# A change to a kernel

A Trainium2 kernel in Tile. Each change is traced through the code before it is run; then its result is given, and at the end why.

## The inputs

From the reference program:

~~~python
D_MODEL = 2048
BATCH = 1
SEQ = 1024
DEPTH = 1
D_MIX = D_MODEL
D_A = D_MIX // 2
CHUNK = 128
A_GROUPS = 8
A_GROUP_W = D_A // A_GROUPS
D_B = D_MIX - D_A
HEAD_DIM = 64
N_Q_HEADS = D_B // HEAD_DIM
N_KV_HEADS = 4
Q_PER_KV = N_Q_HEADS // N_KV_HEADS
D_KV = N_KV_HEADS * HEAD_DIM
WINDOW = 128
BLOCK = WINDOW
ROPE_THETA = 10000.0
NORM_EPS = 1e-5
SPLIT_SIZES = (D_A, D_A, D_A, D_B, D_KV, D_KV, D_B)
D_IN = sum(SPLIT_SIZES)
kernel_name = "hymba_gmlp_swa_sink_adaln"
_first_inputs = setup_inputs
_narrow_inputs = setup_inputs
~~~

The reference program's inputs, by name, type and shape:

~~~text
x: float32 [1, 1024, 2048]
c: float32 [1, 2048]
w_ada: float32 [1, 2048, 6144]
b_ada: float32 [1, 6144]
norm_g: float32 [1, 2048]
w_in: float32 [1, 2048, 5632]
ln_v_g: float32 [1, 1024]
ln_v_b: float32 [1, 1024]
w_spatial: float32 [1, 8, 128, 128]
b_spatial: float32 [1, 8, 128]
sinks: float32 [1, 16]
w_out: float32 [1, 2048, 2048]
w_ada_final: float32 [2048, 4096]
b_ada_final: float32 [4096]
final_norm_g: float32 [2048]
~~~

## The kernel

This version passes the check below.

~~~python
from collections import deque
from contextlib import ExitStack, nullcontext
import numpy as np
import concourse.bass as bass
import concourse.tile as tile
from concourse import mybir
from concourse._compat import with_exitstack
F32 = mybir.dt.float32
F32R = mybir.dt.float32r
AF = mybir.ActivationFunctionType
ALU = mybir.AluOpType
P = 128
D = 2048
S = 1024
HALF = 512
KT = D // P
EPS = 1e-5
NEG = -1e30
NF = 14
NR = 40
GROUPS = ["u0", "u1", "kv", "q0", "q1", "va0", "va1", "zb0", "zb1", "za0", "za1"]
GI = {g: i for i, g in enumerate(GROUPS)}
ADA = {"scale": 0, "shift": 1, "gate": 2, "scale_f": 3, "shift_f": 4}
C_G, C_B, C_FG, C_LG, C_LB, NCOL = 0, 16, 96, 112, 120, 128
def R(t):
    return t.bitcast(F32R)
@with_exitstack
def hybrid_layer(ctx: ExitStack, tc: tile.TileContext, A, out):
    nc = tc.nc
    sp, act, dve, pool, pe = nc.sync, nc.scalar, nc.vector, nc.gpsimd, nc.tensor
    sb = ctx.enter_context(tc.tile_pool(name="sb", bufs=1))
    psum = ctx.enter_context(tc.tile_pool(name="psum", bufs=1, space=bass.MemoryType.PSUM))
    dram = ctx.enter_context(tc.tile_pool(name="dram", bufs=1, space=bass.MemoryType.DRAM))
    def st(shape, name):
        return sb.tile(shape, F32, tag=name, name=name)
    smalls, turn = {}, {}
    def sm(w, tag, bufs=4, p=P):
        i = turn.get(tag, 0)
        turn[tag] = i + 1
        key = (tag, i % bufs)
        if key not in smalls:
            smalls[key] = st([p, w], f"{tag}_s{i}")
        return smalls[key]
    banks8 = {t: [psum.tile([P, 512], F32, tag=f"{t}{i}", name=f"{t}{i}") for i in range(4)] for t in ("mm", "att")}
    def four(tag):
        return banks8[tag]
    sc_bank, pt_bank, pv_bank = banks8["att"][:2], banks8["att"][2], banks8["att"][3]
    cols = st([P, NCOL], "cols")
    cb = st([P, D], "cb")
    ident = st([P, P], "ident")
    mask = st([P, 256], "mask")
    ones = st([P, P], "ones")
    tril = st([P, P], "tril")
    snk = st([P, 16], "snk")
    nsnk = st([P, 16], "nsnk")
    mhalf = st([P, 4], "mhalf")
    scale_c = st([P, KT], "scale_c")
    shift_c = st([P, KT], "shift_c")
    gate_c = st([P, KT], "gate_c")
    scf_c = st([P, KT], "scf_c")
    shf_c = st([P, KT], "shf_c")
    corr = st([P, 16], "corr")
    corr2 = st([P, 8], "corr2")
    rx = [st([P, 4], f"rx{h}") for h in range(2)]
    ssx = st([P, 8], "ssx")
    w_raw = [st([P, 2, 512], f"wr{i}") for i in range(3)]
    w_hi = [st([P, 512], f"wh{i}") for i in range(3)]
    w_lo = [st([P, 512], f"wl{i}") for i in range(3)]
    ring = [st([P, 1024], f"ring{i}") for i in range(3)]
    K1 = [st([P, 640], f"k1_{j}") for j in range(4)]
    K2 = [st([P, 640], f"k2_{j}") for j in range(4)]
    V = [st([P, 4, P], f"v{j}") for j in range(5)]
    Y = [st([P, 2, 512], f"y{j}") for j in range(8)]
    F = [st([P, 512], f"t{i}") for i in range(NF)]
    free = deque(F)
    free_r = deque(st([P, 512], f"r{i}") for i in range(NR))
    cs, pring, tt, zz, misc = F[0:2], F[2:5], F[5:9], F[9:13], F[13]
    def al():
        return free.popleft()
    def fr(*ts):
        free.extend(ts)
    def alr():
        return free_r.popleft()
    def frr(*ts):
        free_r.extend(ts)
    rows_d = dram.tile([5, KT, P], F32, name="rows_d")
    raws = list(w_raw)
    nw = [0, 0]
    lo_pool = [False]
    ahead = [False]
    def boost():
        return tc.high_priority() if ahead[0] else nullcontext()
    def chunk(src):
        r = raws[nw[0] % len(raws)]
        nw[0] += 1
        with boost():
            if nw[0] < 3:
                for i in range(2):
                    sp.dma_start(out=r[:, i, :], in_=src[:, i, :])
            else:
                sp.dma_start(out=r, in_=src)
        return r
    def split_w(r, kk, keep=None, on_pool=False):
        i = nw[1] % 3
        nw[1] += 1
        with boost():
            if keep is not None:
                act.activation(R(keep[:, :256]), r[:, kk, 256:], AF.Copy)
                dve.tensor_tensor(R(keep[:, 256:512]), r[:, kk, 256:], keep[:, :256], op=ALU.subtract)
                act.activation(R(w_hi[i][:, :256]), r[:, kk, :256], AF.Copy)
                dve.tensor_tensor(R(w_lo[i][:, :256]), r[:, kk, :256], w_hi[i][:, :256], op=ALU.subtract)
                return R(w_hi[i]), R(w_lo[i])
            act.activation(R(w_hi[i]), r[:, kk, :], AF.Copy)
            (pool if on_pool else dve).tensor_tensor(R(w_lo[i]), r[:, kk, :], w_hi[i], op=ALU.subtract)
        return R(w_hi[i]), R(w_lo[i])
    nr = [0]
    rings = list(ring)
    def next_ring():
        i = nr[0]
        nr[0] += 1
        return rings[i % len(rings)]
    def mod_col(kind, kt, dst, cuts=(1, 1)):
        acc = C_B + 16 * ADA[kind] + kt
        prev = cols[:, acc:acc + 1]
        for hf in range(2):
            t, n = next_ring(), 1024 // cuts[hf]
            sp.dma_start(out=t, in_=A["ada"][ADA[kind], kt][:, hf * 1024:hf * 1024 + 1024])
            for i in range(cuts[hf]):
                o = dst if hf and i == cuts[1] - 1 else sm(1, "pc")
                w = t[:, n * i:n * i + n]
                c0 = hf * 1024 + n * i
                dve.tensor_tensor_reduce(w, w, cb[:, c0:c0 + n], scale=1.0, scalar=prev,
                                         op0=ALU.mult, op1=ALU.add, accum_out=o)
                prev = o
            yield
    def x_stat(t):
        for hf in range(2):
            r = next_ring()
            sp.dma_start(out=r, in_=A["xn"][4 + t][:, hf * 1024:hf * 1024 + 1024])
            act.activation(r, r, AF.Square, accum_out=ssx[:, 2 * t + hf:2 * t + hf + 1])
            yield
    def rstd_cols(dst, ss, n):
        dve.tensor_scalar(ss, ss, 1.0 / n, EPS, op0=ALU.mult, op1=ALU.add)
        pool.tensor_tensor(dst, ss, mhalf[:, :dst.shape[1]], op=ALU.pow)
    def spread(cols_, b, dst, dg):
        for t in range(4):
            dve.tensor_scalar(dg[:, t * P:t * P + P], ident, cols_[:, t:t + 1], None, op0=ALU.mult)
        for t in range(4):
            pe.matmul(b[:, t * P:t * P + P], lhsT=ones, rhs=dg[:, t * P:t * P + P], start=True, stop=True)
        act.activation(dst, b, AF.Copy)
    def to_row(i, c):
        pe.transpose(pv_bank[:KT, :P], c, ident)
        t = sm(P, "row", bufs=1, p=KT)
        act.activation(t, pv_bank[:KT, :P], AF.Copy)
        sp.dma_start(out=rows_d[i], in_=t)
    def load_row(i, pc, t):
        src = rows_d[i].rearrange("k p -> (k p)")[pc * 512:pc * 512 + 512]
        sp.dma_start(out=t, in_=src.partition_broadcast(P))
        return t
    def mm3(o, lh, ll, rh, rl, first, last):
        pe.matmul(o, lhsT=lh, rhs=rh, start=first, stop=False)
        pe.matmul(o, lhsT=lh, rhs=rl, start=False, stop=False)
        pe.matmul(o, lhsT=ll, rhs=rh, start=False, stop=last)
    Hh, Hl = [None] * KT, [None] * KT
    def feature_major(ps, c, W, kt):
        w = slice(c * P, c * P + P)
        mm3(ps, W[0][:, w], W[1][:, w], R(Hh[kt]), R(Hl[kt]), kt == 0, kt == KT - 1)
    def token_major(ps, t, W, kt, w, opens=True, closes=True):
        tk = slice(t * P, t * P + P)
        mm3(ps, R(Hh[kt])[:, tk], R(Hl[kt])[:, tk], W[0][:, w], W[1][:, w], opens and kt == 0, closes and kt == KT - 1)
    def kt_step(g, banks, W, kt):
        if g == "kv":
            for c in range(2):
                feature_major(banks[c], c, W, kt)
            for t in range(4):
                token_major(banks[2 + t // 2][:, (t % 2) * 256:(t % 2) * 256 + 256], t, W, kt, slice(256, 512),
                            t % 2 == 0, t % 2 == 1)
        elif g in ("va0", "va1"):
            for t in range(4):
                token_major(banks[t], t, W, kt, slice(0, 512))
        else:
            for c in range(4):
                feature_major(banks[c], c, W, kt)
    bg = deque()
    def soon():
        return tc.high_priority(600)
    side = []
    credit = [0.0, 0.0]
    def tick():
        credit[0] += credit[1]
        while credit[0] >= 1 and side:
            credit[0] -= 1
            try:
                next(side[0])
                settle()
            except StopIteration:
                side.pop(0)
    def drain():
        while side:
            credit[0] = 1
            tick()
    def background(n):
        while n > 0 and bg:
            try:
                next(bg[0])
                n -= 1
            except StopIteration:
                bg.popleft()
    def project(gs, tags, per_kt=None, bgn=None, after_kt=None, pool_lo=(), steps=None):
        banks = {g: four(t) for g, t in zip(gs, tags)}
        raw = {}
        for kt, g in steps or [(kt, g) for kt in range(KT) for g in gs]:
            if g == gs[0] and per_kt is not None:
                per_kt(kt)
            if (g, kt // 2) not in raw:
                raw[g, kt // 2] = chunk(A["win"][GI[g], kt // 2])
            W = split_w(raw[g, kt // 2], kt % 2, on_pool=lo_pool[0] or (g in pool_lo and kt > 1))
            kt_step(g, banks[g], W, kt)
            if g == gs[-1]:
                if after_kt is not None:
                    after_kt(kt)
                tick()
                if bgn and kt % 2:
                    background(bgn[kt // 2 % len(bgn)])
        return banks
    def grab(dst, ps):
        with tc.high_priority():
            act.activation(dst, ps, AF.Copy)
    def rope(X1, X2, ta, tb, cos, sin):
        dve.tensor_tensor(ta, X1, cos, op=ALU.mult)
        pool.tensor_tensor(tb, X2, sin, op=ALU.mult)
        dve.tensor_tensor(ta, ta, tb, op=ALU.subtract)
        dve.tensor_tensor(tb, X1, sin, op=ALU.mult)
        pool.tensor_tensor(X2, X2, cos, op=ALU.mult)
        dve.tensor_tensor(X2, X2, tb, op=ALU.add)
        act.activation(R(X1), ta, AF.Copy)
        dve.tensor_tensor(R(ta), ta, X1, op=ALU.subtract)
        act.activation(R(tb), X2, AF.Copy)
        dve.tensor_tensor(R(X2), X2, tb, op=ALU.subtract)
        return X1, tb, ta, X2
    def k_stack(parts, j):
        h1, h2, l1, l2 = parts
        rs = slice(32 * j, 32 * j + 32)
        for k, (a, b) in ((K1[j], (h1, h2)), (K2[j], (l1, l2))):
            for r, s in enumerate((a, b, a, b)):
                sp.dma_start(out=k[32 * r:32 * r + 32, P:], in_=s[rs])
    def q_stack(parts, pair):
        Q = [alr() for _ in range(2)]
        for i in range(2):
            hh = 2 * pair + i
            for r, s in enumerate(parts):
                sp.dma_start(out=Q[i][32 * r:32 * r + 32], in_=s[32 * hh:32 * hh + 32])
        return Q
    def v_stage(ps):
        for t in range(4):
            src = ps[t // 2][:, (t % 2) * 256:(t % 2) * 256 + 256].rearrange("p (k d) -> p k d", k=4)
            v = V[1 + t]
            act.activation(R(v[:, :, 0:64]), src, AF.Copy)
            dve.tensor_tensor(R(v[:, :, 64:128]), src, v[:, :, 0:64], op=ALU.subtract)
    def scores(h, kv, pair, n, Q):
        i0 = turn.get("sc", 0)
        turn["sc"] = i0 + 1
        h0 = 4 * kv + 2 * pair
        sps, p = sc_bank[i0 % 2], pring[i0 % len(pring)]
        lo = P if h == 0 and n == 0 else 0
        mk = mask[:, lo:]
        nm, d2, e2, r2 = sm(2, "nm"), sm(2, "d2"), sm(2, "e2"), sm(2, "r2")
        ps = [p[:, 256 * i + lo:256 * i + 256] for i in range(2)]
        os = [sps[:, 256 * i + lo:256 * i + 256] for i in range(2)]
        ks = slice(n * P + lo, n * P + 256)
        for i in range(2):
            q = R(Q[i])[:, n * P:n * P + P]
            pe.matmul(os[i], lhsT=q, rhs=R(K1[kv])[:, ks], start=True, stop=False)
            pe.matmul(os[i], lhsT=q, rhs=R(K2[kv])[:, ks], start=False, stop=True)
        with soon():
            for i in range(2):
                dve.tensor_tensor_reduce(ps[i], os[i], mk, scale=-0.125, scalar=nsnk[:, h0 + i:h0 + i + 1],
                                         op0=ALU.add, op1=ALU.min, accum_out=nm[:, i:i + 1])
            dve.tensor_tensor(e2, snk[:, h0:h0 + 2], nm, op=ALU.add)
            for i in range(2):
                act.activation(ps[i], ps[i], AF.Exp, bias=nm[:, i:i + 1], scale=-1.0, accum_out=d2[:, i:i + 1])
            act.activation(e2, e2, AF.Exp)
            dve.tensor_tensor(d2, d2, e2, op=ALU.add)
            dve.reciprocal(r2, d2)
            act.activation(ps[0], ps[0], AF.Copy, scale=r2[:, 0:1])
            dve.tensor_tensor(ps[1], ps[1], r2[:, 1:2].broadcast_to((P, 256 - lo)), op=ALU.mult)
        return p, lo // P
    def probs_t(p, j0):
        for j in range(j0, 2):
            for i in range(2):
                c = 256 * j + P * i
                pe.transpose(pt_bank[:, c:c + P], p[:, 256 * i + P * j:256 * i + P * j + P], ident)
        ph, pl = alr(), alr()
        with soon():
            w = slice(256 * j0, 512)
            act.activation(R(ph[:, w]), pt_bank[:, w], AF.Copy)
            dve.tensor_tensor(R(pl[:, w]), pt_bank[:, w], ph[:, w], op=ALU.subtract)
        return ph, pl, j0
    def values(kv, pair, n, ph, pl, j0):
        pv = pv_bank
        for j in range(j0, 2):
            v = R(V[n + j])[:, kv, :]
            pe.matmul(pv[:, :256], lhsT=v, rhs=R(ph)[:, 256 * j:256 * j + 256], start=j == j0, stop=False)
            pe.matmul(pv[:, :256], lhsT=v, rhs=R(pl)[:, 256 * j:256 * j + 256], start=False, stop=j == 1)
        frr(ph, pl)
        y = Y[4 + kv][:, pair, n * P:n * P + P]
        tmp = sm(P, "av", bufs=2)
        with soon():
            act.activation(tmp[:64], pv[64:, :P], AF.Copy)
            act.activation(tmp[64:], pv[:64, P:256], AF.Copy)
            dve.tensor_tensor(y[:64], pv[:64, :P], tmp[:64], op=ALU.add)
            dve.tensor_tensor(y[64:], pv[64:, P:256], tmp[64:], op=ALU.add)
    def x_pair(kv):
        return Y[4 + kv][:, 0, :], Y[4 + kv][:, 1, :]
    def tpair(i):
        return tt[2 * (i % 2)], tt[2 * (i % 2) + 1]
    Qs, parts = {}, {}
    def rope_q(kv):
        parts[kv] = rope(*x_pair(kv), *tpair(kv), *cs)
    def stack(kv, pair):
        Qs[kv, pair] = q_stack(parts[kv], pair)
    done = [0]
    def attention(h):
        units = [(kv, pair, n) for kv in range(4) for pair in range(2) for n in range(4)]
        p, pt = {}, {}
        for s_ in range(len(units) + 3):
            if 0 <= s_ - 2 < len(units):
                pt[s_ - 2] = probs_t(*p.pop(s_ - 2))
            if 0 <= s_ - 3:
                values(*units[s_ - 3], *pt.pop(s_ - 3))
                done[0] = s_ - 2
            if s_ < len(units):
                kv, pair, n = units[s_]
                p[s_] = scores(h, kv, pair, n, Qs[kv, pair])
                if n == 3:
                    frr(*Qs.pop((kv, pair)))
                    if kv < 3:
                        stack(kv + 1, pair)
                if pair == 0 and n == 2 and kv < 3:
                    rope_q(kv + 1)
            yield
    spat_d = dram.tile([2, P, 1024], F32, name="spat_d")
    def prep_spatial(h):
        wsp, rg = ring[:2]
        if h:
            sp.dma_start(out=wsp, in_=spat_d[0])
            sp.dma_start(out=rg, in_=spat_d[1])
            return wsp, rg
        sp.dma_start(out=wsp.rearrange("p (g t) -> p g t", g=8), in_=A["wsT"])
        sp.dma_start(out=rg, in_=A["bs"].rearrange("g t -> (g t)").partition_broadcast(P))
        dve.tensor_tensor(wsp.rearrange("p (g t) -> p g t", g=8), wsp.rearrange("p (g t) -> p g t", g=8),
                          tril.unsqueeze(1).broadcast_to((P, 8, P)), op=ALU.mult)
        for q in range(2):
            b = sc_bank[q]
            for i in range(4):
                pe.matmul(b[:, i * P:i * P + P], lhsT=ones, rhs=wsp[:, (4 * q + i) * P:(4 * q + i + 1) * P], start=True, stop=True)
            for i in range(4):
                g = 4 * q + i
                ri = rg[:, g * P:g * P + P]
                dve.scalar_tensor_tensor(ri, b[:, i * P:i * P + P], cols[:, C_LB + g:C_LB + g + 1], ri, op0=ALU.mult, op1=ALU.add)
        sp.dma_start(out=spat_d[0], in_=wsp)
        sp.dma_start(out=spat_d[1], in_=rg)
        return wsp, rg
    def norm_v(h):
        assert not waiting
        if h == 0:
            for i in range(2):
                load_row(4, i, zz[i])
        for t in range(4):
            va = [Y[t][:, i, :] for i in range(2)]
            if h == 0:
                for i in range(2):
                    dve.scalar_tensor_tensor(va[i], va[i], rx[0][:, t:t + 1], zz[i], op0=ALU.mult, op1=ALU.add)
                yield
            stt, mv, rs = sm(12, "bst"), sm(2, "mv"), sm(1, "rs")
            for i in range(2):
                dve.bn_stats(stt[:, 6 * i:6 * i + 6], va[i])
            dve.bn_aggr(mv, stt.rearrange("p (a b) -> p a b", a=2))
            dve.tensor_scalar(mv[:, 1:2], mv[:, 1:2], EPS, None, op0=ALU.add)
            pool.tensor_tensor(rs, mv[:, 1:2], mhalf[:, :1], op=ALU.pow)
            yield
            for i in range(2):
                dve.tensor_scalar(va[i], va[i], mv[:, 0:1], rs, op0=ALU.subtract, op1=ALU.mult)
            yield
    S_ = cs + pring + tt[:3]
    def spatial(wsp, rg):
        for g in range(8):
            b = banks8["att"][g % 4]
            for t in range(4):
                pe.matmul(b[:, t * P:t * P + P], lhsT=Y[t][:, g // 4, (g % 4) * P:(g % 4) * P + P],
                          rhs=wsp[:, g * P:g * P + P], start=True, stop=True)
            dve.scalar_tensor_tensor(S_[g].rearrange("p (a b) -> p a b", a=4), b.rearrange("p (a b) -> p a b", a=4),
                                     cols[:, C_LG + g:C_LG + g + 1],
                                     rg[:, g * P:g * P + P].unsqueeze(1).broadcast_to((P, 4, P)),
                                     op0=ALU.mult, op1=ALU.add)
            if g % 2:
                yield
    waiting = []
    def z_mul(base):
        for c in range(4):
            y = Y[base + c // 2][:, c % 2, :]
            pool.tensor_tensor(y, y, zz[c], op=ALU.mult)
    def settle():
        while waiting and done[0] >= waiting[0][1]:
            z_mul(waiting.pop(0)[0])
    def silu_gate(ps, base, need=0):
        for c in range(4):
            with tc.high_priority():
                act.activation(zz[c], ps[c], AF.Silu)
        waiting.append((base, need))
        settle()
    def u_gate(ps, base, s):
        for c in range(4):
            grab(Y[base + c // 2][:, c % 2, :], ps[c])
        for c in range(4):
            y = Y[base + c // 2][:, c % 2, :]
            dve.tensor_tensor(y, y, s[c], op=ALU.mult)
    def build_h(kt, x, rb):
        sh = shift_c[:, kt:kt + 1]
        dve.scalar_tensor_tensor(x, x, scale_c[:, kt:kt + 1], rb, op0=ALU.mult, op1=ALU.mult)
        act.activation(R(Hh[kt]), x, AF.Identity, bias=sh)
        dve.scalar_tensor_tensor(R(Hl[kt]), x, sh, Hh[kt], op0=ALU.add, op1=ALU.subtract)
    ORDER = [4, 5, 6, 7, 0, 1, 2, 3]
    def split_y(js):
        for j in js:
            for i in range(2):
                a, b = alr(), alr()
                act.activation(R(a), Y[j][:, i, :], AF.Copy)
                dve.tensor_tensor(R(b), Y[j][:, i, :], a, op=ALU.subtract)
                Hh[2 * j + i], Hl[2 * j + i] = a, b
    def out_evac(ps, t, c0, w, grow, ssq, k, am):
        s = al()
        x = Y[2 * t + c0 // 1024][:, (c0 // 512) % 2, c0 % 512:c0 % 512 + w]
        dve.tensor_tensor(s[:, :w], ps, grow, op=ALU.mult)
        dve.tensor_tensor(x, x, s[:, :w], op=ALU.add)
        act.activation(s[:, :w], x, AF.Square, accum_out=ssq[:, k:k + 1])
        if am is not None:
            dve.tensor_tensor(x, x, am, op=ALU.mult)
        fr(s)
    def y_mm(ps, f, t, Wh, Wl, first, last):
        tk = slice(t * P, t * P + P)
        mm3(ps, R(Hh[f])[:, tk], R(Hl[f])[:, tk], Wh, Wl, first, last)
    x_d = dram.tile([4, P, D], F32, name="x_d")
    r0 = st([P, 4], "r0")
    def rows_bg(Am, Bm):
        for j in range(8):
            t, hf = j // 2, j % 2
            w = slice(1024 * hf, 1024 * hf + 1024)
            x = next_ring()
            sp.dma_start(out=x, in_=x_d[t][:, w])
            for i in range(2):
                xi = x[:, 512 * i:512 * i + 512]
                dve.scalar_tensor_tensor(xi, xi, r0[:, t:t + 1], Am[2 * hf + i], op0=ALU.mult, op1=ALU.mult)
                dve.tensor_tensor(xi, xi, Bm[2 * hf + i], op=ALU.add)
            sp.dma_start(out=out[t][:, w], in_=x)
            yield
    def out_phase(h):
        G = [load_row(0, c, al()) for c in range(4)]
        Am = [load_row(1, c, al()) for c in range(4)] if h else [None] * 4
        Bm = [load_row(2, c, al()) for c in range(4)] if h else [None] * 4
        for j in ORDER:
            t, hf = 4 * h + j // 2, j % 2
            sp.dma_start(out=Y[j], in_=A["xn"][t][:, hf * 1024:hf * 1024 + 1024])
        if h:
            bg.append(rows_bg(Am, Bm))
        ssq = sm(20, "ssq", bufs=1)
        for c in range(4):
            if c == 3 and h:
                break
            bk = four("att" if c % 2 == 0 else "mm")
            for pr in range(8):
                raw = chunk(A["wout"][c, pr])
                for kk in range(2):
                    W = split_w(raw, kk)
                    f = 2 * ORDER[pr] + kk
                    for t in range(4):
                        y_mm(bk[t], f, t, W[0], W[1], pr == 0 and kk == 0, pr == 7 and kk == 1)
                    if c == 3:
                        frr(Hh[f], Hl[f])
                background(pr % 2)
            for t in range(4):
                out_evac(bk[t], t, 512 * c, 512, G[c], ssq, 5 * t + c, Am[c])
        if h == 0:
            fr(*G)
            v4 = sm(4, "v4")
            dve.reduce_sum(v4, ssq.rearrange("p (t c) -> p t c", c=5)[:, :, :4], axis=mybir.AxisListType.X)
            rstd_cols(r0, v4, D)
            for j in range(8):
                sp.dma_start(out=x_d[j // 2][:, 1024 * (j % 2):1024 * (j % 2) + 1024], in_=Y[j].rearrange("p a b -> p (a b)"))
            return
        hold = [alr() for _ in range(8)] + [k[:, :512] for k in K1 + K2]
        bk = four("mm")
        for pr in range(8):
            raw = chunk(A["wout"][3, pr])
            for kk in range(2):
                W = split_w(raw, kk, hold[2 * pr + kk])
                f = 2 * ORDER[pr] + kk
                for t in range(4):
                    y_mm(bk[t][:, :256], f, t, W[0][:, :256], W[1][:, :256], pr == 0 and kk == 0, pr == 7 and kk == 1)
        for t in range(4):
            out_evac(bk[t][:, :256], t, 1536, 256, G[3][:, :256], ssq, 5 * t + 3, Am[3][:, :256])
        bk = four("att")
        for t in range(4):
            for i in range(KT):
                W = R(hold[i])
                y_mm(bk[t][:, :256], 2 * ORDER[i // 2] + i % 2, t, W[:, :256], W[:, 256:512], i == 0, i == KT - 1)
            if t == 3:
                finish_last(bk[t][:, :256], ssq, G[3][:, 256:], Am[3][:, 256:], Bm)
            else:
                out_evac(bk[t][:, :256], t, 1792, 256, G[3][:, 256:], ssq, 5 * t + 4, Am[3][:, 256:])
                finish(t, ssq, Bm)
    def scaled(x, r, b, share=False):
        if share:
            act.activation(x, x, AF.Copy, scale=r)
            pool.tensor_tensor(x, x, b, op=ALU.add)
        else:
            dve.scalar_tensor_tensor(x, x, r, b, op0=ALU.mult, op1=ALU.add)
    def finish(t, ssq, Bm):
        v, r = sm(1, "fv"), sm(1, "frs")
        dve.reduce_sum(v, ssq[:, 5 * t:5 * t + 5], axis=mybir.AxisListType.X)
        rstd_cols(r, v, D)
        for hf in range(2):
            for i in range(2):
                scaled(Y[2 * t + hf][:, i, :], r, Bm[2 * hf + i], bool(hf and i))
            sp.dma_start(out=out[4 + t][:, hf * 1024:hf * 1024 + 1024], in_=Y[2 * t + hf].rearrange("p a b -> p (a b)"))
    def finish_last(ps, ssq, G, Am, Bm):
        pre, v, r, s = sm(1, "fpre"), sm(1, "fv"), sm(1, "frs"), al()
        dve.reduce_sum(pre, ssq[:, 15:19], axis=mybir.AxisListType.X)
        x = Y[7][:, 1, 256:]
        dve.tensor_tensor(s[:, :256], ps, G, op=ALU.mult)
        dve.tensor_tensor(x, x, s[:, :256], op=ALU.add)
        dve.tensor_tensor_reduce(s[:, :256], x, x, scale=1.0, scalar=pre, op0=ALU.mult, op1=ALU.add, accum_out=v)
        rstd_cols(r, v, D)
        dve.tensor_tensor(x, x, Am, op=ALU.mult)
        fr(s)
        for c0, w in ((0, 512), (1536, 512), (512, 512), (1024, 512)):
            c, o = c0 // 512, c0 % 512
            x = Y[6 + c // 2][:, c % 2, o:o + w]
            scaled(x, r, Bm[c][:, o:o + w], c0 == 1536)
            sp.dma_start(out=out[7][:, c0:c0 + w], in_=x)
    pool.memset(ones, 1.0)
    sp.dma_start(out=cb[:1, 1024:], in_=A["c"][1024:].unsqueeze(0))
    act.dma_start(out=cb[:, :1024], in_=A["c"][:1024].partition_broadcast(P))
    act.activation(cb[:, :1024], cb[:, :1024], AF.Silu)
    for q in range(2, 4):
        w = slice(512 * q, 512 * q + 512)
        pe.matmul(banks8["att"][q], lhsT=ones[:1, :], rhs=cb[:1, w], start=True, stop=True)
        act.activation(cb[:, w], banks8["att"][q], AF.Silu)
    dve.memset(mhalf, -0.5)
    sp.dma_start(out=cols, in_=A["cols"])
    dve.tensor_scalar(cols[:, C_B:C_B + 16], cols[:, C_B:C_B + 16], 1.0, None, op0=ALU.add)
    dve.tensor_scalar(cols[:, C_B + 48:C_B + 64], cols[:, C_B + 48:C_B + 64], 1.0, None, op0=ALU.add)
    X = [F[i // 2] if i % 2 == 0 else Y[4 + i // 4][:, (i // 2) % 2, :] for i in range(KT)]
    acc, rb, sq = F[8], F[9], F[10:12]
    rings = ring + [y.rearrange("p a b -> p (a b)") for y in Y[1:4]]
    raws = w_raw + Y[:1]
    def g1_kt(kt):
        if kt == 2:
            sp.dma_start(out=ident, in_=A["ident"])
        for _ in mod_col("scale", kt, scale_c[:, kt:kt + 1], (1, 1) if kt else (1, 2)):
            pass
        sp.dma_start(out=X[kt], in_=A["xT"][0, kt])
        Hh[kt], Hl[kt] = alr(), alr()
        a = scale_c[:, kt:kt + 1]
        dve.tensor_tensor(a, a, cols[:, C_G + kt:C_G + kt + 1], op=ALU.mult)
        act.activation(R(Hh[kt]), X[kt], AF.Copy, scale=a)
        dve.scalar_tensor_tensor(R(Hl[kt]), X[kt], a, Hh[kt], op0=ALU.mult, op1=ALU.subtract)
        if kt == 0:
            act.activation(acc, X[kt], AF.Square)
        else:
            q = sq[kt % 2]
            act.activation(q, X[kt], AF.Square)
            pool.tensor_tensor(acc, acc, q, op=ALU.add)
    vb = project(["va0", "va1"], ["mm", "att"], per_kt=g1_kt, pool_lo=("va0",),
                 steps=[(kt, g) for kt in range(KT - 2) for g in ("va0", "va1")]
                 + [(kt, g) for g in ("va0", "va1") for kt in (KT - 2, KT - 1)])
    rings = list(ring)
    raws = list(w_raw)
    nr[0] = nw[0] = 0
    def g1_evac(i, t):
        grab(Y[t][:, i, :], vb[("va0", "va1")[i]][t])
    g1_evac(0, 0)
    with tc.high_priority():
        b = banks8["mm"][0]
        for t in range(4):
            pe.matmul(b[:, t:t + 1], lhsT=acc[:, t * P:t * P + P], rhs=ones[:, :1], start=True, stop=True)
        v4 = sm(4, "v4")
        dve.tensor_scalar(v4, b[:, :4], 1.0 / D, EPS, op0=ALU.mult, op1=ALU.add)
        pool.tensor_tensor(rx[0], v4, mhalf, op=ALU.pow)
        spread(rx[0], b, rb, sq[0])
    for i in range(2):
        for t in range(4):
            if i + t:
                g1_evac(i, t)
    def g2_kt(kt):
        for _ in mod_col("shift", kt, shift_c[:, kt:kt + 1]):
            pass
        build_h(kt, X[kt], rb)
    kq = project(["kv", "q0"], ["att", "mm"], per_kt=g2_kt, pool_lo=('q0',))
    sp.dma_start(out=tril, in_=A["tril"])
    sp.dma_start(out=mask, in_=A["mask"])
    sp.dma_start(out=snk, in_=A["sinks"].partition_broadcast(P))
    dve.tensor_scalar(nsnk, snk, -1.0, None, op0=ALU.mult)
    def gate_bg():
        for kt in range(KT):
            yield from mod_col("gate", kt, gate_c[:, kt:kt + 1])
        to_row(0, gate_c)
        for t in range(4):
            yield from x_stat(t)
    def corr_bg():
        to_row(3, shift_c)
        for pc in range(4):
            load_row(3, pc, misc)
            for c2 in range(4):
                t = next_ring()
                sp.dma_start(out=t, in_=A["wvaT"][pc, c2])
                for i in range(2):
                    c = 2 * c2 + i
                    acc_ = corr[:, c:c + 1] if pc % 2 else corr2[:, c:c + 1]
                    prev = 0.0 if pc == 0 else (corr2 if pc % 2 else corr)[:, c:c + 1]
                    ti = t[:, 512 * i:512 * i + 512]
                    dve.tensor_tensor_reduce(ti, ti, misc, scale=1.0, scalar=prev,
                                             op0=ALU.mult, op1=ALU.add, accum_out=acc_)
                yield
        to_row(4, corr)
    def final_bg():
        for kt in range(KT):
            yield from mod_col("scale_f", kt, scf_c[:, kt:kt + 1])
        dve.tensor_tensor(scf_c, scf_c, cols[:, C_FG:C_FG + 16], op=ALU.mult)
        to_row(1, scf_c)
        for kt in range(KT):
            yield from mod_col("shift_f", kt, shf_c[:, kt:kt + 1])
        to_row(2, shf_c)
    dve.memset(corr, 0.0)
    bg.append(corr_bg())
    bg.append(gate_bg())
    def half(h, kq):
        ahead[0] = True
        done[0], credit[0], credit[1] = 0, 0.0, 0.0
        for i, n in enumerate(("cos", "sin")):
            sp.dma_start(out=cs[i], in_=A[n][h])
        for i in range(2):
            grab(zz[2 + i], kq["kv"][i])
        def q_grab(ps, kvs):
            for i in range(4):
                grab(x_pair(kvs[i // 2])[i % 2], ps[i])
        q_grab(kq["q0"], (0, 1))
        kparts = rope(zz[2], zz[3], zz[0], zz[1], *cs)
        k_stack(kparts, 0)
        rope_q(0)
        stack(0, 0)
        v_stage(kq["kv"][2:])
        stack(0, 1)
        for j in range(1, 4):
            k_stack(kparts, j)
        lo_pool[0] = h == 0
        side.append(attention(h))
        def start(kt):
            if kt == 6:
                credit[0], credit[1] = 0.0, (0.74 if h == 0 else 0.58)
        q1 = project(["q1"], ["mm"], bgn=(0, 1) if h else (1,), after_kt=start)["q1"]
        q_grab(q1, (2, 3))
        if h:
            for i, g in enumerate(("va0", "va1")):
                ps = project([g], ["mm"], bgn=(0, 1))[g]
                for t in range(4):
                    grab(Y[t][:, i, :], ps[t])
        silu_gate(project(["zb0"], ["mm"], bgn=(0, 1) if h else (1, 1, 1, 1, 1, 1, 2, 1))["zb0"], 4, 16)
        ln = norm_v(h)
        def ln_step(kt):
            if kt >= 4:
                next(ln, None)
        zb1 = project(["zb1"], ["mm"], bgn=(h,), after_kt=ln_step)["zb1"]
        for _ in ln:
            pass
        silu_gate(zb1, 6, 32)
        rings[:] = ring[2:]
        wr = prep_spatial(h)
        side.append(spatial(*wr))
        ps = project(["u0"], ["mm"], bgn=(h,))["u0"]
        drain()
        rings[:] = ring
        lo_pool[0] = False
        u_gate(ps, 0, S_[:4])
        u_gate(project(["u1"], ["mm"], bgn=(2 - h,))["u1"], 2, S_[4:])
        silu_gate(project(["za0"], ["mm"], bgn=(2 - h,))["za0"], 0)
        def release(kt):
            frr(Hh[kt], Hl[kt])
        ps = project(["za1"], ["mm"], bgn=(2 - h,), after_kt=release)["za1"]
        split_y((4, 5, 6, 7))
        split_y((0, 1))
        silu_gate(ps, 2)
        split_y((2, 3))
        background(1000)
        if h:
            fr(*[cb[:, 512 * i:512 * i + 512] for i in range(4)])
        out_phase(h)
    half(0, kq)
    bg.append(final_bg())
    v4 = sm(4, "v4")
    sx = ssx.rearrange("p (t two) -> p t two", two=2)
    dve.tensor_tensor(v4, sx[:, :, 0], sx[:, :, 1], op=ALU.add)
    rstd_cols(rx[1], v4, D)
    rb, dg = al(), al()
    with tc.high_priority():
        spread(rx[1], pt_bank, rb, dg)
    fr(dg)
    for kt in range(KT):
        x = al()
        sp.dma_start(out=x, in_=A["xT"][1, kt])
        Hh[kt], Hl[kt] = alr(), alr()
        build_h(kt, x, rb)
        fr(x)
    fr(rb)
    for j in range(4):
        act.activation(R(K1[j][:, :P]), K1[j][:, 512:], AF.Copy)
        act.activation(R(K2[j][:, :P]), K2[j][:, 512:], AF.Copy)
    V[0], V[4] = V[4], V[0]
    kq = project(["kv"], ["att"], bgn=(1,))
    kq.update(project(["q0"], ["mm"], bgn=(1,)))
    half(1, kq)
def kernel(x, c, w_ada, b_ada, norm_g, w_in, ln_v_g, ln_v_b, w_spatial, b_spatial,
           sinks, w_out, w_ada_final, b_ada_final, final_norm_g):
    import concourse.bacc as bacc
    from concourse.bass_utils import run_bass_kernel_spmd
    def col(v):
        return np.asarray(v).reshape(-1, P).T
    x = np.asarray(x).reshape(S, D)
    w_ada = np.asarray(w_ada)[0]
    w_fin = np.asarray(w_ada_final)
    b_ada = np.asarray(b_ada)[0]
    b_fin = np.asarray(b_ada_final)
    w_in = np.asarray(w_in)[0]
    w_out = np.asarray(w_out)[0]
    parts = [w_ada[:, D:2 * D], w_ada[:, :D], w_ada[:, 2 * D:], w_fin[:, D:], w_fin[:, :D]]
    biases = [b_ada[D:2 * D], b_ada[:D], b_ada[2 * D:], b_fin[D:], b_fin[:D]]
    ada = np.stack([p.T.reshape(KT, P, D) for p in parts])
    cols = np.concatenate([col(np.asarray(norm_g)[0])] + [col(b) for b in biases]
                          + [col(final_norm_g), col(np.asarray(ln_v_g)[0]), col(np.asarray(ln_v_b)[0])], axis=1)
    u, va, za = w_in[:, :1024], w_in[:, 1024:2048], w_in[:, 2048:3072]
    q, k, v, zb = w_in[:, 3072:4096], w_in[:, 4096:4352], w_in[:, 4352:4608], w_in[:, 4608:]
    qp = q.reshape(D, 4, 4, 2, 32).transpose(0, 1, 3, 2, 4).reshape(D, 1024)
    kp = k.reshape(D, 4, 2, 32).transpose(0, 2, 1, 3).reshape(D, 256)
    blocks = {"u0": u[:, :512], "u1": u[:, 512:], "kv": np.concatenate([kp, v], 1), "q0": qp[:, :512], "q1": qp[:, 512:],
              "va0": va[:, :512], "va1": va[:, 512:], "zb0": zb[:, :512], "zb1": zb[:, 512:],
              "za0": za[:, :512], "za1": za[:, 512:]}
    win = np.stack([blocks[g].reshape(8, 2, P, 512).transpose(0, 2, 1, 3) for g in GROUPS])
    wout = w_out.reshape(8, 2, P, 4, 512).transpose(3, 0, 2, 1, 4)[:, [4, 5, 6, 7, 0, 1, 2, 3]]
    inv = (np.float32(10000.0) ** (-np.arange(0, 64, 2, dtype=np.float32) / np.float32(64))).astype(np.float32)
    ang = (np.arange(S, dtype=np.float32)[:, None] * inv[None, :]).astype(np.float32)
    cos = np.tile(np.cos(ang).T, (4, 1)).reshape(P, 2, 512).transpose(1, 0, 2)
    sin = np.tile(np.sin(ang).T, (4, 1)).reshape(P, 2, 512).transpose(1, 0, 2)
    qi, kj = np.arange(P)[:, None], np.arange(256)[None, :]
    rel = qi + P - kj
    ok = (rel >= 0) & (rel < P)
    mask = np.where(ok, 0.0, NEG).astype(np.float32)
    arrays = {
        "xT": x.T.reshape(KT, P, 2, 512).transpose(2, 0, 1, 3),
        "xn": x.reshape(8, P, D),
        "c": np.asarray(c).reshape(D),
        "ada": ada,
        "cols": cols,
        "wvaT": va.T.reshape(4, 2, P, 4, 512).transpose(3, 0, 2, 1, 4).reshape(4, 4, P, 1024),
        "win": win,
        "wout": wout,
        "wsT": np.asarray(w_spatial)[0].transpose(2, 0, 1),
        "bs": np.asarray(b_spatial)[0],
        "sinks": np.asarray(sinks)[0],
        "cos": cos, "sin": sin, "mask": mask,
        "ident": np.eye(P, dtype=np.float32),
        "tril": np.triu(np.ones((P, P), np.float32)),
    }
    arrays = {n: np.ascontiguousarray(a) for n, a in arrays.items()}
    nc = bacc.Bacc("TRN2", target_bir_lowering=False, num_devices=1, dynamic_dma_scratch_size=1024)
    A = {n: nc.dram_tensor(n, a.shape, mybir.dt.from_np(a.dtype), kind="ExternalInput").ap() for n, a in arrays.items()}
    out = nc.dram_tensor("out", (8, P, D), F32, kind="ExternalOutput").ap()
    with tile.TileContext(nc) as tc:
        hybrid_layer(tc, A, out)
    r = run_bass_kernel_spmd(nc, [arrays], core_ids=[0])
    return r.results[0]["out"].reshape(1, S, D)
~~~

## The check

Each version is built for the chip and then run in the instruction-level simulator with its race detector on. The run must end, and the outputs must be finite and agree with the reference within bounds. A version can fail by a data race, a semaphore race, a deadlock, NaN or inf, wrong values, a read of memory that it has not written, or a refusal by the build. The simulator fills memory that was never written with NaN and refuses most reads of bytes that still belong to an earlier tile. Tile gives a tile its slot at its first write; tiles of one tag take their slots in the order in which the code first writes them, while other ready work may be reordered; a deadlock over slots is found when the kernel is built.

## Change 1, to the kernel above

~~~diff
--- before.py
+++ after.py
@@ -64,9 +64,9 @@
     rx = [st([P, 4], f"rx{h}") for h in range(2)]
     ssx = st([P, 8], "ssx")
     w_raw = [st([P, 2, 512], f"wr{i}") for i in range(3)]
+    ring = [st([P, 2, 512], f"ring{i}") for i in range(3)]
     w_hi = [st([P, 512], f"wh{i}") for i in range(3)]
     w_lo = [st([P, 512], f"wl{i}") for i in range(3)]
-    ring = [st([P, 1024], f"ring{i}") for i in range(3)]
     K1 = [st([P, 640], f"k1_{j}") for j in range(4)]
     K2 = [st([P, 640], f"k2_{j}") for j in range(4)]
     V = [st([P, 4, P], f"v{j}") for j in range(5)]
@@ -84,14 +84,19 @@
     def frr(*ts):
         free_r.extend(ts)
     rows_d = dram.tile([5, KT, P], F32, name="rows_d")
-    raws = list(w_raw)
+    raws, rings = deque(w_raw), deque(ring)
     nw = [0, 0]
+    def turn_of(q):
+        q.rotate(-1)
+        return q[-1]
+    def flat(t):
+        return t.rearrange("p a b -> p (a b)")
     lo_pool = [False]
     ahead = [False]
     def boost():
         return tc.high_priority() if ahead[0] else nullcontext()
     def chunk(src):
-        r = raws[nw[0] % len(raws)]
+        r = turn_of(raws)
         nw[0] += 1
         with boost():
             if nw[0] < 3:
@@ -113,12 +118,8 @@
             act.activation(R(w_hi[i]), r[:, kk, :], AF.Copy)
             (pool if on_pool else dve).tensor_tensor(R(w_lo[i]), r[:, kk, :], w_hi[i], op=ALU.subtract)
         return R(w_hi[i]), R(w_lo[i])
-    nr = [0]
-    rings = list(ring)
     def next_ring():
-        i = nr[0]
-        nr[0] += 1
-        return rings[i % len(rings)]
+        return flat(turn_of(rings))
     def mod_col(kind, kt, dst, cuts=(1, 1)):
         acc = C_B + 16 * ADA[kind] + kt
         prev = cols[:, acc:acc + 1]
@@ -148,10 +149,10 @@
         for t in range(4):
             pe.matmul(b[:, t * P:t * P + P], lhsT=ones, rhs=dg[:, t * P:t * P + P], start=True, stop=True)
         act.activation(dst, b, AF.Copy)
-    def to_row(i, c):
-        pe.transpose(pv_bank[:KT, :P], c, ident)
+    def to_row(i, c, bank=pv_bank):
+        pe.transpose(bank[:KT, :P], c, ident)
         t = sm(P, "row", bufs=1, p=KT)
-        act.activation(t, pv_bank[:KT, :P], AF.Copy)
+        act.activation(t, bank[:KT, :P], AF.Copy)
         sp.dma_start(out=rows_d[i], in_=t)
     def load_row(i, pc, t):
         src = rows_d[i].rearrange("k p -> (k p)")[pc * 512:pc * 512 + 512]
@@ -340,8 +341,8 @@
                     rope_q(kv + 1)
             yield
     spat_d = dram.tile([2, P, 1024], F32, name="spat_d")
-    def prep_spatial(h):
-        wsp, rg = ring[:2]
+    def prep_spatial(h, held):
+        wsp, rg = map(flat, held)
         if h:
             sp.dma_start(out=wsp, in_=spat_d[0])
             sp.dma_start(out=rg, in_=spat_d[1])
@@ -441,7 +442,7 @@
         tk = slice(t * P, t * P + P)
         mm3(ps, R(Hh[f])[:, tk], R(Hl[f])[:, tk], Wh, Wl, first, last)
     x_d = dram.tile([4, P, D], F32, name="x_d")
-    r0 = st([P, 4], "r0")
+    r0 = st([P, 4], "rs0")
     def rows_bg(Am, Bm):
         for j in range(8):
             t, hf = j // 2, j % 2
@@ -455,7 +456,6 @@
             sp.dma_start(out=out[t][:, w], in_=x)
             yield
     def out_phase(h):
-        G = [load_row(0, c, al()) for c in range(4)]
         Am = [load_row(1, c, al()) for c in range(4)] if h else [None] * 4
         Bm = [load_row(2, c, al()) for c in range(4)] if h else [None] * 4
         for j in ORDER:
@@ -477,7 +477,11 @@
                         y_mm(bk[t], f, t, W[0], W[1], pr == 0 and kk == 0, pr == 7 and kk == 1)
                     if c == 3:
                         frr(Hh[f], Hl[f])
-                background(pr % 2)
+                background(pr % 2 if h else 1)
+            if c == 0:
+                while len(bg) > 1 and not h:
+                    background(1)
+                G = [load_row(0, c, al()) for c in range(4)]
             for t in range(4):
                 out_evac(bk[t], t, 512 * c, 512, G[c], ssq, 5 * t + c, Am[c])
         if h == 0:
@@ -485,8 +489,6 @@
             v4 = sm(4, "v4")
             dve.reduce_sum(v4, ssq.rearrange("p (t c) -> p t c", c=5)[:, :, :4], axis=mybir.AxisListType.X)
             rstd_cols(r0, v4, D)
-            for j in range(8):
-                sp.dma_start(out=x_d[j // 2][:, 1024 * (j % 2):1024 * (j % 2) + 1024], in_=Y[j].rearrange("p a b -> p (a b)"))
             return
         hold = [alr() for _ in range(8)] + [k[:, :512] for k in K1 + K2]
         bk = four("mm")
@@ -552,8 +554,8 @@
     dve.tensor_scalar(cols[:, C_B + 48:C_B + 64], cols[:, C_B + 48:C_B + 64], 1.0, None, op0=ALU.add)
     X = [F[i // 2] if i % 2 == 0 else Y[4 + i // 4][:, (i // 2) % 2, :] for i in range(KT)]
     acc, rb, sq = F[8], F[9], F[10:12]
-    rings = ring + [y.rearrange("p a b -> p (a b)") for y in Y[1:4]]
-    raws = w_raw + Y[:1]
+    rings.extend(Y[1:4])
+    raws.append(Y[0])
     def g1_kt(kt):
         if kt == 2:
             sp.dma_start(out=ident, in_=A["ident"])
@@ -574,9 +576,7 @@
     vb = project(["va0", "va1"], ["mm", "att"], per_kt=g1_kt, pool_lo=("va0",),
                  steps=[(kt, g) for kt in range(KT - 2) for g in ("va0", "va1")]
                  + [(kt, g) for g in ("va0", "va1") for kt in (KT - 2, KT - 1)])
-    rings = list(ring)
-    raws = list(w_raw)
-    nr[0] = nw[0] = 0
+    raws, rings = deque(w_raw), deque(ring)
     def g1_evac(i, t):
         grab(Y[t][:, i, :], vb[("va0", "va1")[i]][t])
     g1_evac(0, 0)
@@ -604,7 +604,8 @@
     def gate_bg():
         for kt in range(KT):
             yield from mod_col("gate", kt, gate_c[:, kt:kt + 1])
-        to_row(0, gate_c)
+        to_row(0, gate_c, banks8["mm"][3])
+    def stat_bg():
         for t in range(4):
             yield from x_stat(t)
     def corr_bg():
@@ -634,6 +635,11 @@
     dve.memset(corr, 0.0)
     bg.append(corr_bg())
     bg.append(gate_bg())
+    bg.append(stat_bg())
+    def join():
+        nonlocal rings
+        raws.extend(list(rings)[:2])
+        rings = raws
     def half(h, kq):
         ahead[0] = True
         done[0], credit[0], credit[1] = 0, 0.0, 0.0
@@ -674,25 +680,27 @@
         for _ in ln:
             pass
         silu_gate(zb1, 6, 32)
-        rings[:] = ring[2:]
-        wr = prep_spatial(h)
+        held = [rings.popleft(), rings.popleft()]
+        wr = prep_spatial(h, held)
         side.append(spatial(*wr))
         ps = project(["u0"], ["mm"], bgn=(h,))["u0"]
         drain()
-        rings[:] = ring
+        rings.extend(held)
+        if h == 0:
+            join()
         lo_pool[0] = False
         u_gate(ps, 0, S_[:4])
-        u_gate(project(["u1"], ["mm"], bgn=(2 - h,))["u1"], 2, S_[4:])
-        silu_gate(project(["za0"], ["mm"], bgn=(2 - h,))["za0"], 0)
+        u_gate(project(["u1"], ["mm"], bgn=(1,))["u1"], 2, S_[4:])
+        silu_gate(project(["za0"], ["mm"], bgn=(1,))["za0"], 0)
         def release(kt):
             frr(Hh[kt], Hl[kt])
-        ps = project(["za1"], ["mm"], bgn=(2 - h,), after_kt=release)["za1"]
+        ps = project(["za1"], ["mm"], bgn=(1,), after_kt=release)["za1"]
         split_y((4, 5, 6, 7))
         split_y((0, 1))
         silu_gate(ps, 2)
         split_y((2, 3))
-        background(1000)
         if h:
+            background(1000)
             fr(*[cb[:, 512 * i:512 * i + 512] for i in range(4)])
         out_phase(h)
     half(0, kq)
@@ -715,6 +723,8 @@
     for j in range(4):
         act.activation(R(K1[j][:, :P]), K1[j][:, 512:], AF.Copy)
         act.activation(R(K2[j][:, :P]), K2[j][:, 512:], AF.Copy)
+    for j in range(8):
+        sp.dma_start(out=x_d[j // 2][:, 1024 * (j % 2):1024 * (j % 2) + 1024], in_=flat(Y[j]))
     V[0], V[4] = V[4], V[0]
     kq = project(["kv"], ["att"], bgn=(1,))
     kq.update(project(["q0"], ["mm"], bgn=(1,)))
~~~

### Trace

1. Hunks in order.
 - `ring` becomes three `[P, 2, 512]` tiles, with the same bytes per partition as before.
 - `raws` and `rings` become deques. `turn_of` and `flat` are new, and `nr` and the resets go.
 - `to_row` takes `bank`, by default `pv_bank`.
 - `prep_spatial` takes `held`.
 - The `r0` tile gets tag `rs0`.
 - `out_phase`: `G` is loaded after the `c == 0` matmuls; background runs once per `pr` when h=0; the stores to `x_d` go.
 - The first-projection rings use `extend` and `append`.
 - `gate_bg` uses `banks8["mm"][3]`, and its statistics part moves to `stat_bg`.
 - `join` merges two ring tiles into `raws` and makes `rings` the same deque.
 - `half`: pop and extend of `held`; counts become `(1,)`; `background(1000)` runs only when h=1.
 - The `x_d` stores come after the K copies.

2. Names. `chunk`, `next_ring`, `join` and `half` share the enclosing `raws` and `rings`. `join` declares `nonlocal rings` and only mutates `raws`. `half` no longer assigns either. The outer rebinding `raws, rings = deque(w_raw), deque(ring)` precedes `join`. No printed line still uses `nr`. `pv_bank` exists before `def to_row`. All resolve.

3. Rotation. `q.rotate(-1); return q[-1]` hands out the former head and leaves it last: w0, w1, w2, w0. In the first projection `raws` is w0, w1, w2, Y0 and `rings` is ring0..2, Y1..3, the same order as the old index arithmetic. `nw[0] < 3` now splits the DMA only for the first chunks, which changes the form of later transfers and not their bytes.

4. Shapes. `chunk` on a ring tile writes `r` whole and `split_w` reads `r[:, kk, :]`, which `[P, 2, 512]` supports. `next_ring` returns `flat(...)`, `[P, 1024]`, which `mod_col`, `x_stat`, `corr_bg` and `rows_bg` use. `wsp.rearrange("p (g t) -> p g t", g=8)` splits a contiguous 1024 run. Legal forms.

5. Can a shared deque overwrite a chunk between kt even and kt odd? After `join`, chunk n is loaded at kt even and read by `split_w` at kt and kt+1. Ring users run in `background`, guarded by `if bgn and kt % 2`, hence after the second read was issued. `tick` advances `attention` or `spatial`, and neither calls `next_ring`. In `out_phase`, `background` follows both kk trips. Each generator finishes with its ring tile before yielding (`rows_bg` issues its store first). Later overwrites are tracked hazards on the same tile.

6. Held tiles. With h=0, two rings are popped, one stays, and u0 has `bgn=(0,)`. `drain()` exhausts `spatial` before `rings.extend(held)`; then `join` gives `raws` five entries, and one ring is simply unused. With h=1, `rings` is `raws`: five minus two leaves three for u0's chunks and its eight background steps. wsp and rg are outside the deque until `drain()` ends. No clobber.

7. When does `to_row(0, gate_c, mm[3])` run in half 0? `corr_bg` yields 4×4=16 times and `gate_bg` 16×2=32. Steps run: q1 8; zb0 1+1+1+1+1+1+2+1=9, total 17; zb1 and u0 0; u1 25; za0 33; za1 41; then `out_phase` c=0 adds 8, total 49. A `StopIteration` is not counted, so `to_row(0)` runs on step 49, in c=0 at pr=7. That column accumulates in `four("att")`, and `mm` is idle after za1's `silu_gate`. The default bank would have landed on the open att[3] group; mm[3] avoids it. c=1 reopens mm[3] with `start=True`, after the tracked read by `act.activation`.

8. Is row 0 written before its load? Step 49 issues `sp.dma_start(out=rows_d[0])`; afterwards bg holds only `stat_bg`, so `while len(bg) > 1` exits and `G` loads. Program order is write then read on a tracked DRAM tile. `G` is first read by `out_evac` of c=0, just below. For h=1 the same row is still in DRAM.

9. `to_row(4)` runs on step 17, at the last background call of zb0, before `norm_v` loads row 4. It uses `pv_bank` between attention steps, and `values` opens and closes its group inside one step. Closed by `stop=j == 1`.

10. `stat_bg`: one yield at step 49, then seven in c=1; the eighth call there ends it. ssx is full before `dve.tensor_tensor(v4, sx[:, :, 0]...)`. Without `background(1000)`, nothing else is outstanding: bg is empty when `final_bg` is appended.

11. Half 1 counts for `final_bg`, 64 yields: kv 8, q0 16, q1 20, va0 24, va1 28, zb0 32, zb1 40, u0 48, u1 56, za0 64. `to_row(1)` runs on step 33 in zb1, where the projection is on mm and attention groups are closed between steps. `to_row(2)` runs in za1 on att[3], idle since `spatial` was drained. `Am` and `Bm` load after both.

12. Moved `G` and the F pool. For h=0: four for G plus one `s` out of 14. For h=1: Am, Bm, G take 12 of 18 (14 plus four slices of cb), with one for `s`. `misc` (F[13]) ended at step 16. cb is freed only when h=1, after `final_bg`.

13. Moved `x_d` stores. Between `out_phase(0)` and the stores, code writes F tiles, H tiles and the K heads, not Y. Y is next overwritten by `q_grab` in half 1, after the stores in program order. `rows_bg` reads `x_d[t]` later still, with the same t and half mapping.

14. Tag `rs0`: does it collide? `sm(1, "rs")` makes `rs_s0`, so it does not. Its former tag `r0` was also that of the first `free_r` tile; the new one is private, so `r0` can live until `rows_bg`.

15. Space, bytes per partition with 32-byte padding: small constants and cb 11936, weights and ring 36864, K 20480, V 10240, Y 32768, F 28672, r tiles 81920, `sm` tiles about 3168, total 226048, and at most 32 more for `rs0`: 226080. Against about 228,200 there are about 2,100 bytes left.

16. Weighing. The riskiest new access is the transpose into mm[3] from the background queue. It is placed by the 49-step count, in c=0 where `bk = four("att")`. The second is the shared deque, closed by `if bgn and kt % 2`. No step leaves a fault, so the forecast is that the version passes.

Verdict before the run: it passes the check (chance of passing: 88 in 100).

### Result

The version passed the check.

## Why change 1 passed

A near version deadlocked:

~~~text
DeadlockException: Deadlock detected!
Tile r0_180 (needed by I-5522, InstTensorTensor from kernel.py::141) is waiting for a slot of tag 'r0' (without tag= or offset=, a tile's tag is its name) of pool 'sb' (bufs=1); all of that tag's slots are held by r0_137.
If the tiles on a line above must be live at the same time, raise bufs= for their tag or give some of them another tag.
  line 772, in kernel: with tile.TileContext(nc) as tc:
~~~

From that version to this one (the hunks that bear on the fault; 13 others are left out):

~~~diff
--- before.py
+++ after.py
@@ -93,5 +97,5 @@
         return tc.high_priority() if ahead[0] else nullcontext()
     def chunk(src):
-        r = slot()
+        r = turn_of(raws)
         nw[0] += 1
         with boost():
@@ -439,10 +443,10 @@
         mm3(ps, R(Hh[f])[:, tk], R(Hl[f])[:, tk], Wh, Wl, first, last)
     x_d = dram.tile([4, P, D], F32, name="x_d")
-    r0 = st([P, 4], "r0")
+    r0 = st([P, 4], "rs0")
     def rows_bg(Am, Bm):
         for j in range(8):
             t, hf = j // 2, j % 2
             w = slice(1024 * hf, 1024 * hf + 1024)
-            x = flat(slot())
+            x = next_ring()
             sp.dma_start(out=x, in_=x_d[t][:, w])
             for i in range(2):
@@ -630,4 +636,9 @@
     bg.append(corr_bg())
     bg.append(gate_bg())
+    bg.append(stat_bg())
+    def join():
+        nonlocal rings
+        raws.extend(list(rings)[:2])
+        rings = raws
     def half(h, kq):
         ahead[0] = True
@@ -670,23 +681,25 @@
             pass
         silu_gate(zb1, 6, 32)
-        held = [slots.popleft(), slots.popleft()]
+        held = [rings.popleft(), rings.popleft()]
         wr = prep_spatial(h, held)
         side.append(spatial(*wr))
         ps = project(["u0"], ["mm"], bgn=(h,))["u0"]
         drain()
-        slots.extend(held)
+        rings.extend(held)
+        if h == 0:
+            join()
         lo_pool[0] = False
         u_gate(ps, 0, S_[:4])
-        u_gate(project(["u1"], ["mm"], bgn=(2 - h,))["u1"], 2, S_[4:])
-        silu_gate(project(["za0"], ["mm"], bgn=(2 - h,))["za0"], 0)
+        u_gate(project(["u1"], ["mm"], bgn=(1,))["u1"], 2, S_[4:])
+        silu_gate(project(["za0"], ["mm"], bgn=(1,))["za0"], 0)
         def release(kt):
             frr(Hh[kt], Hl[kt])
-        ps = project(["za1"], ["mm"], bgn=(2 - h,), after_kt=release)["za1"]
+        ps = project(["za1"], ["mm"], bgn=(1,), after_kt=release)["za1"]
         split_y((4, 5, 6, 7))
         split_y((0, 1))
         silu_gate(ps, 2)
         split_y((2, 3))
-        background(1000)
         if h:
+            background(1000)
             fr(*[cb[:, 512 * i:512 * i + 512] for i in range(4)])
         out_phase(h)
~~~

The easiest place to break was the small tile `r0`. `st` uses the name as the tag, and `free_r` already makes a [P, 512] tile named `r0`. The pool has `bufs=1`, so the small one cannot be written until the big one has had its last access.

The near version ran into exactly that: `r0_180`, needed by I-5522 (the write in `rstd_cols`), waits for `r0_137`. The loop likely closes through the loads, which the message does not list. `rows_bg` reads `r0` on a tile taken by `slot()`, and `chunk` takes weight tiles from the same queue. A later weight load waits for `rows_bg` to finish, `rows_bg` waits for `r0`, and the big tile stays held until output matmuls (`y_mm`) that need those weights have run.

The old passing kernel has the same duplicate tag. There `rings` and `raws` were separate, so a stalled `rows_bg` held up no weights and could finish late.

This change removes that protection with `rings = raws` in `join`, but `r0 = st([P, 4], "rs0")` gives the tile its own slot. The rule on tags comes from the message. Keeping the old name with `join` was not run. The other risk, the gate row's transpose, goes to `banks8["mm"][3]` while c=0 uses `att`.

On a chip. No chip run of this version is shown, and a pass in the simulator leaves that open.

The trace in hindsight. The forecast was right. Step 14 decided it: the former tag was shared and `rs0` is private. It did not connect this with step 5's shared deque, where the duplicate tag becomes a cycle, so step 16 closes the deque by `if bgn and kt % 2` alone and ranks another access first.

Step 7 is false in "the open att[3] group": step 49 comes after both kk trips of pr=7, where `pr == 7 and kk == 1` has closed it. The bank then holds finished sums that `out_evac` has not read.

The counts 17, 49, 33 and 64 hold on recount, as do 226080 and about 2,100 bytes left. The pass settles the build's space and slot questions. No step rested on a left-out line.

To carry over. When a change lets background loads share buffers with weight loads, check that every tile the background work reads has a tag of its own in a `bufs=1` pool, including tags formed from names such as `f"r{i}"`.
